# A change to a kernel

A Trainium2 kernel in Tile. Each change is traced through the code before it is run; then its result is given, and at the end why.

## The inputs

From the reference program:

~~~python
D_MODEL = 1024
BATCH = 1
SEQ = 256
DEPTH = 2
MLA_HEADS = 8
MLA_Q_RANK = 512
MLA_KV_RANK = 256
MLA_NOPE = 128
MLA_ROPE = 64
MLA_V = 128
ROPE_THETA = 10000.0
Q_BLOCK = 128
NSA_HEADS = 16
NSA_GROUPS = 4
NSA_DK = 96
NSA_DV = 64
CMP_LEN = 32
CMP_STRIDE = 16
SEL_BLOCK = 64
SEL_TOPN = 16
WINDOW = 512
NSA_Q_BLOCK = 64
N_BRANCH = 3
FORCE = 1e6
REL_BUCKETS = 32
REL_MAX_DIST = 128
D_FF = 2816
N_EXPERTS = 8
TOP_K = 2
D_FF_EXPERT = 3584
MOE_BLOCK = 256
LN_EPS = 1e-5
RMS_EPS = 1e-6
kernel_name = 'hybrid_mla_nsa_deepnorm_moe'
~~~

The reference program's inputs, by name, type and shape:

~~~text
x: float32 [1, 256, 1024]
mla_w_in: float32 [1, 1024, 832]
mla_q_norm: float32 [1, 512]
mla_w_q_up: float32 [1, 512, 1536]
mla_kv_norm: float32 [1, 256]
mla_w_kv_up: float32 [1, 256, 2048]
mla_w_out: float32 [1, 1024, 1024]
nsa_w_in: float32 [1, 1024, 3504]
nsa_cmp_pe_k: float32 [1, 32, 96]
nsa_cmp_w1_k: float32 [1, 32, 96, 96]
nsa_cmp_w2_k: float32 [1, 96, 96]
nsa_cmp_pe_v: float32 [1, 32, 64]
nsa_cmp_w1_v: float32 [1, 32, 64, 64]
nsa_cmp_w2_v: float32 [1, 64, 64]
nsa_w_out: float32 [1, 1024, 1024]
rel_bias: float32 [32, 16]
ffn_w_gate: float32 [1, 1024, 2816]
ffn_w_up: float32 [1, 1024, 2816]
ffn_w_down: float32 [1, 2816, 1024]
moe_w_router: float32 [1, 1024, 8]
moe_w_gate: float32 [1, 8, 1024, 3584]
moe_w_up: float32 [1, 8, 1024, 3584]
moe_w_down: float32 [1, 8, 3584, 1024]
ln_mix_g: float32 [2, 1024]
ln_mix_b: float32 [2, 1024]
ln_ffn_g: float32 [2, 1024]
ln_ffn_b: float32 [2, 1024]
~~~

## The kernel

This version passes the check below. Parts that the changes do not touch are left out, as marked.

~~~python
import math
from collections import deque
from contextlib import ExitStack
import concourse.bass as bass
import concourse.tile as tile
from concourse import mybir
F32 = mybir.dt.float32
F32R = mybir.dt.float32r
I32 = mybir.dt.int32
AF = mybir.ActivationFunctionType
ALU = mybir.AluOpType
AX = mybir.AxisListType
D = 1024
NEG = -1e30
ALPHA = math.sqrt(2.0)
LN_EPS = 1e-5
RMS_EPS = 1e-6
# ... lines 18 to 24 stand in the diff
    ctx = ExitStack()
    ctx.enter_context(tc.manual_schedule(engines={mybir.EngineType.PE}))
    man = ctx.enter_context(ExitStack())
    man.enter_context(tc.manual_schedule(engines={mybir.EngineType.DVE, mybir.EngineType.Activation, mybir.EngineType.Pool}))
    cp = ctx.enter_context(tc.tile_pool(name="const", bufs=1))
    st = ctx.enter_context(tc.tile_pool(name="stream", bufs=1))
    xp = ctx.enter_context(tc.tile_pool(name="xs", bufs=1))
    xo = ctx.enter_context(tc.tile_pool(name="xo", bufs=1))
    ps = ctx.enter_context(tc.tile_pool(name="ps", bufs=1, space=bass.MemoryType.PSUM))
    dp = ctx.enter_context(tc.tile_pool(name="dram", bufs=1, space=bass.MemoryType.DRAM))
    uid = [0]
    def nm(p):
        uid[0] += 1
        return f"{p}{uid[0]}"
    def f(ap):
        return ap.bitcast(F32)
    def pA():
        return ps.tile([128, 512], F32, tag="A", bufs=4, name=nm("pa"))
    def pB():
        return ps.tile([128, 512], F32, tag="B", bufs=2, name=nm("pb"))
    def pT():
        return ps.tile([128, 512], F32, tag="T", bufs=2, name=nm("pt"))
    HL, NR = 5, 5
    def slot(pool_, tag, bufs=1):
        return lambda: pool_.tile([128, 2048], F32, tag=tag, bufs=bufs, name=nm("raw"))
    s_raw = slot(st, "raw", NR)
    cyc = deque([s_raw])
    def load(src, shape, where=None):
        n = 1
        for s in shape:
            n *= s
        assert n <= 2048
# ... lines 57 to 80 left out
    def flush(n=99):
        for _ in range(min(n, len(los))):
            los.popleft()()
    free = deque(range(HL))
    def ring_half(z, n, dt=F32R):
        return st.tile([128, 1024], dt, tag=f"{z}{n}", bufs=1, name=nm(z))
    def split_half(raw, i, own=None, later=False, done=None, n_=None):
# ... lines 88 to 91 left out
        else:
            if n_ is None:
                free.rotate(-1)
                n_ = free[-1]
            hi, lo = ring_half("whi", n_), ring_half("wlo", n_)
        src = r[i]
        act.copy(hi[:, :h], src)
        def rest():
            (pool if later == "pool" else dve).tensor_tensor(lo[:, :h], src, f(hi[:, :h]), op=ALU.subtract)
            if done:
                done()
        los.append(rest)
        if later is not True:
            flush()
# ... lines 106 to 109 left out
        def w(k, c0=0, c1=None):
            return tuple(t[:, k % (na // 2), c0:nb if c1 is None else c1] for t in parts[k // (na // 2)])
# ... lines 112 to 114 left out
    class Chunk:
        def __init__(self, key, src, shape, uses, own, auto):
            self.key, self.src, self.shape, self.own, self.auto = key, src, shape, own, auto
            self.where, self.prev = None, []
            self.uses = [uses, uses]
            self.raw, self.parts, self.blocked = None, [None, None], own is not None
            self.whole = [False, False]
            self.plain, self.n = False, len(plan)
    cur = [0]
    plan, chunks, halves, ring, nload, last_in = [], {}, deque(), deque(), [0], {}
    places = {"raw": s_raw, "four": lambda: four()}
    for z in ("xna", "xnb", "lng", "xTh", "xTl"):
        places[z] = slot(xp, z)
    for z in ("s1", "s2", "x3Th", "x3Tl"):
        places[z] = lambda z=z: slot(ep, z)()
    places["xe"] = slot(xo, "xe", 2)
    for z in ("whi", "wlo"):
        places[z] = lambda z=z: ring_half(z, given[0], F32)
    def add(key, src, shape, uses, own=None, auto=True, where="raw", plain=False):
        c = Chunk(key, src, shape, uses, own, auto)
        c.plain = plain
        for z in dict.fromkeys(where) if isinstance(where, list) else [where]:
            q = last_in.setdefault(z, [])
            m = {"raw": NR, "four": 99, "xe": 2}.get(z, 1)
            if len(q) >= m:
                c.prev.append(q[-m])
            q.append(c)
        c.where = [places[z] for z in where] if isinstance(where, list) else places[where]
        plan.append(c)
        chunks[key] = c
        if not plain:
            halves.extend([(c, 0), (c, 1)])
    def fetch(c):
        assert all(z.whole[1] for z in c.prev), c.key
        c.raw = load(c.src() if callable(c.src) else c.src, c.shape, c.where)
    def loads():
        while nload[0] < len(plan):
            c = plan[nload[0]]
            if c.auto:
                if not all(z.whole[1] for z in c.prev):
# ... lines 155 to 157 left out
    def pump(n=1, later=False):
        for _ in range(n):
            if not halves:
                return
            c, i = halves[0]
            if c.raw is None or c.blocked or c.n > cur[0] + 5 and c.key[0][0] == "m" and len(c.key) > 3:
                return
            if c.own is None:
                if not free:
                    if ring[0][0].uses[ring[0][1]] > 0:
                        return
                    free.append(ring.popleft()[2])
                    if len(free) + len(ring) > ring_n[0]:
                        given.append(free.pop())
                        continue
                n_ = free.popleft()
                ring.append((c, i, n_))
            elif i == 0:
                c.own = c.own()
            halves.popleft()
            def done(c=c, i=i):
                c.whole[i] = True
                loads()
            c.parts[i] = split_half(c.raw, i, c.own, later, done, None if c.own else n_)
    def raw_of(*key):
        c = chunks[key]
        cur[0] = c.n
        assert c.plain and c.raw is not None, key
# ... lines 186 to 190 left out
    def used(*key):
        chunks[key].uses, chunks[key].whole = [0, 0], [True, True]
        loads()
    def get(*key):
# ... lines 195 to 197 left out
        def w(k, c0=0, c1=None):
            i = k // (na // 2)
            while c.parts[i] is None:
                m = len(halves)
                pump()
                assert len(halves) < m, (key, k, halves[0][0].key, ring[0][0].key if ring else None)
            if not c.whole[i]:
                flush()
            c.uses[i] -= 1
            assert c.uses[i] >= 0, key
            return tuple(t[:, k % (na // 2), c0:nb if c1 is None else c1] for t in c.parts[i])
        return w
    ring_n, given = [HL], []
    auto = [True]
    def mm3(o, l, r, first, last):
        lh, ll = l
        rh, rl = r
        pe.matmul(o, lh, rh, start=first, stop=False)
        pe.matmul(o, lh, rl, start=False, stop=False)
        pe.matmul(o, ll, rh, start=False, stop=last)
        if auto[0]:
            pump()
# ... lines 220 to 225 left out
    def fill(n):
        for _ in range(min(n, len(fq))):
            fq.popleft()()
# ... lines 229 to 246 left out
    def own_e():
        return [xo.tile([128, 2048], F32R, tag="xe", bufs=2, name=nm("woe")) for _ in range(2)]
    def own_m():
        return [ep.tile([128, 2048], F32R, tag=z, bufs=1, name=nm("wom")) for z in ("y", "s2")]
    for i in range(4):
        add(("win", i), wi[:, 2 * i:2 * i + 2, :], (2, 832), 7, where="raw" if i else ["xnb", "xe"])
# ... lines 253 to 262 left out
        add(("d", i), *rows(a["ffn_w_down"][0], i), 4, own)
    add_gu(0, own_f)
    add_gu(1, own_f)
    for i in range(2, NP):
        add_gu(i)
        add_d(i - 2, own_f if i == NP - 1 else None)
    add_d(NP - 2, own_f)
    add_d(NP - 1)
    add(("vs",), wn[:, :, 2560:2816], (8, 256), 8)
    for i in range(2):
        add(("vg", i), wn[:, 4 * i:4 * i + 4, 3200:3504], (4, 304), 4, None if i else own_e)
    ctile = {}
    cols = [("kc", 1536, 3), ("vc", 1920, 2), ("nq0", 0, 3), ("ks", 2176, 3), ("kw", 2816, 3)]
    cols += [(f"nq{g}", 384 * g, 3) for g in range(1, 4)]
    cols = [(k, c, c0 + 128 * c) for k, c0, n in cols for c in range(n)]
    for i in range(0, len(cols), 2):
        for j, (k, c, c0) in enumerate(cols[i:i + 2]):
            ctile[k, c] = i // 2, j
        add(("ct", i // 2), [wn[:, :, c0:c0 + 128] for _, _, c0 in cols[i:i + 2]], (16, 128), 8)
    if len(cols) % 2:
        c = plan[-1]
        c.uses[1], c.whole[1] = 0, True
        halves.pop()
    for kp in range(4):
        add(("no", kp), *rows(a["nsa_w_out"][0], kp), 4, own_x if kp == 1 else None,
            where=["xnb", "lng", "raw", "raw"][kp])
    order = [0]
    def widths(e):
        if e == 0:
# ... lines 292 to 298 stand in the diff
    def moe_src(key):
        k, e, j, i = key[:4]
        c0, wd = widths(e)[j]
        w = a[{"mg": "moe_w_gate", "mu": "moe_w_up", "md": "moe_w_down"}[k]][0]
        w = w[0] if e == 0 else w[bass.ds(order[e], 1)][0]
        if k == "md":
            if key[4:]:
                return w[c0:c0 + 512, i * 512:(i + 1) * 512].rearrange("(k p) n -> p k n", p=128)
            r0 = c0 + i * 256
            return w[r0:r0 + 256, :].rearrange("(k p) n -> p k n", p=128)
        m = 2 if wd == 1024 else 4
        return w.rearrange("(k p) n -> p k n", p=128)[:, m * i:m * i + m, c0:c0 + wd]
    def moe_keys():
        prev = None
        for e in range(E):
            for j, (c0, wd) in enumerate(widths(e)):
                for k in ("mg", "mu"):
                    yield from ((k, e, j, i) for i in range(wd // 256))
                if prev:
                    m = widths(prev[0])[prev[1]][1] // 256
                    yield from (("md", *prev, i) for i in ((0, 2, 1, 3) if m == 4 and prev[0] in PLAIN else range(m)))
                prev = e, j
        yield from (("md", *prev, i, 1) for i in range(2))
    first = [["four"] * 2] * 4 + ["raw"] * 5 + ["s1", "xe", "xTh", "xTl", "xna", "xe", "s2", "x3Tl", ["whi", "wlo"]]
    then = ["raw"] * 5 + ["s1", "xTh", "xTl", "xna", "s2", "x3Tl", ["whi", "wlo"]]
    keys = list(moe_keys())
    seq = first + then * 4 + (then + ["x3Th"]) * 30
    for n, key in enumerate(keys):
        where = seq[n]
        if n == len(keys) - 1 and not isinstance(where, list):
            where = seq[n + 1] if isinstance(seq[n + 1], list) else seq[n:n + 2]
        add(key, lambda key=key: moe_src(key), moe_shape(key), 4 if n < 4 else 2, own_m if n == 0 else None, auto=n >= len(first), where=where,
            plain=is_plain(key))
# ... lines 332 to 362 left out
    def evac2(hi, lo, src, hv=None):
        act.copy(hi, src)
        dve.tensor_tensor(lo, src, f(hi), op=ALU.subtract)
    def transpose_x(xn, xT, t, kk, bank=None):
        p = (bank or pT)()
        for i in range(4):
            k = 4 * kk + i
            pe.transpose(p[:, i * 128:(i + 1) * 128], xn[:, t, k * 128:(k + 1) * 128], ident)
        evac2(*(z[:, 4 * kk:4 * kk + 4, t * 128:(t + 1) * 128] for z in xT), p.rearrange("p (k n) -> p k n", k=4))
    def rpow(o, i):
        pool.tensor_tensor(o, i, nhalf.to_broadcast(list(i.shape)) if i.shape[-1] > 1 else nhalf, op=ALU.pow)
    H = [slice(0, 512), slice(512, 1024)]
# ... lines 375 to 378 left out
    def ln_square(sm, r, hf, scr):
        if hf == 0:
            dve.tensor_scalar(sm[:, 2:3], sm[:, 0:1], -2.0 / D, None, op0=ALU.mult)
        act.activation(scr, r[:, H[hf]], AF.Square, bias=sm[:, 2:3], accum_out=sm[:, 3 + hf:4 + hf])
# ... lines 383 to 385 left out
    def ln_rstd(sm):
        dve.tensor_scalar(sm[:, 7:8], sm[:, 3:4], sm[:, 4:5], 1.0 / D, op0=ALU.add, op1=ALU.mult)
        dve.tensor_scalar(sm[:, 7:8], sm[:, 7:8], sm[:, 6:7], LN_EPS, op0=ALU.subtract, op1=ALU.add)
        rpow(sm[:, 8:9], sm[:, 7:8])
    def ln_gain(sm, r, z, g, hf):
        dve.scalar_tensor_tensor(z[:, H[hf]], r[:, H[hf]], sm[:, 5:6], g[:, H[hf]], op0=ALU.add, op1=ALU.mult)
    def ln_out(sm, z, b, hf):
        dve.scalar_tensor_tensor(z[:, H[hf]], z[:, H[hf]], sm[:, 8:9], b[:, H[hf]], op0=ALU.mult, op1=ALU.add)
    def ln_tile(xr, hsrc, xn, t, g, b):
        r = xn[:, t, :]
        sm = ln_sums()
        def s1():
            scr = ln_scr()
            for i, c in enumerate(H):
# ... lines 400 to 414 left out
    for kk in range(2):
        for t in range(2):
            transpose_x(x0, xT, t, kk, pT if kk else pA)
        pump(1)
# ... lines 419 to 430 left out
    pump(2)
# ... lines 432 to 435 left out
    for j in (6, 0, 1, 2, 3, 4, 5):
        for k in (6, 7):
            latent(j, k)
        if j == 6:
            act.copy(krl, krp[:64, :256])
# ... lines 441 to 444 left out
        dve.scalar_tensor_tensor(lT[1][:, j, :], p, gq[:, j:j + 1], f(lT[0][:, j, :]), op0=ALU.mult, op1=ALU.subtract)
# ... lines 446 to 448 left out
    pump(3)
# ... lines 450 to 455 left out
    def q_rope(t):
# ... lines 457 to 459 left out
        pqr.append(p)
# ... lines 461 to 486 left out
    def rope_kT():
# ... lines 488 to 490 left out
        act.copy(krT, p[:, :256])
# ... lines 492 to 503 left out
    def rope_qT(t):
# ... lines 505 to 507 left out
        act.copy(qrT[:, :, t * 128:(t + 1) * 128], p.rearrange("p (c n) -> p c n", c=4))
# ... lines 509 to 538 left out
    act.copy(kr, p[:, :128].rearrange("p (t n) -> p t n", t=2))
# ... lines 540 to 549 left out
    pump(2)
# ... lines 551 to 554 left out
    act.copy(rbc, p.rearrange("p (q n) -> p q n", q=2))
    pq.append(go(1))
# ... lines 557 to 564 left out
    pump(2)
# ... lines 566 to 569 left out
    pump(2)
    g_ln, b_ln = bc_load(a["ln_mix_g"][0], a["ln_mix_b"][0])
    oT = tuple(xo.tile([128, 8, 256], F32R, tag="xe", bufs=2, name=nm("oT")) for _ in range(2))
# ... lines 573 to 598 left out
    def att_t(h):
        sm_, _ = aS.pop(h)
# ... lines 601 to 604 left out
        act.copy(pt_, p[:, :384])
        aS[h, 1] = pt_
    def att_v(h):
        pt_ = aS.pop((h, 1))
# ... lines 609 to 612 left out
    def accum(acc, t, w, lhs, kp, nk, kks=(0, 1)):
        if acc[t] is None:
            acc[t] = [pA(), pA()]
        for kk in kks:
            k = 2 * kp + kk
            for hf in range(2):
                mm3(acc[t][hf], lhs(k, t * 128, t * 128 + 128), w(kk, hf * 512, hf * 512 + 512), k == 0, k == nk - 1)
    acc = [None, None]
    def cut(pair):
        return lambda k, c0, c1: (pair[0][:, k, c0:c1], pair[1][:, k, c0:c1])
    def wo(t, kp, kks=(0, 1)):
        accum(acc, t, get("mo", kp), cut(oT), kp, 8, kks)
# ... lines 625 to 631 left out
    for h in range(8):
# ... lines 633 to 637 left out
        pump(2)
# ... lines 639 to 653 left out
    pump(2)
    wo(0, 3)
    L = [ln_tile(x0, acc[t], x1, t, g_ln, b_ln) for t in range(2)]
    now(L[0])
    wo(1, 2)
    pump(2, 'pool')
# ... lines 660 to 673 left out
    pump(1)
    now(L[1][2:])
    pump(1)
# ... lines 677 to 688 left out
    def nat_h(i, t):
        p = pn.pop((i, t))
# ... lines 691 to 694 left out
    def nat_T(i):
        hT = h_tiles()
        for t in range(2):
# ... lines 698 to 700 left out
            evac2(*(z[:, :, t * 128:(t + 1) * 128] for z in hT), p[:, :256].rearrange("p (c n) -> p c n", c=2))
        return hT
# ... lines 703 to 727 left out
    def ffn_gu(i):
        hT = h_tiles()
# ... lines 730 to 735 left out
        for c in range(2):
# ... lines 737 to 741 left out
            evac2(hT[0][:, c, :], hT[1][:, c, :], hh)
        return hT
    acc = [None, None]
    hTs = {}
    def dn(t, i):
        accum(acc, t, get("d", i), lambda k, c0, c1: tuple(z[:, k % 2, c0:c1] for z in hTs[i]), i, FF // 128)
    hTs[0] = nat_T(0)
    for i in range(2, NP):
# ... lines 750 to 755 left out
        if i == 4:
            p = pT()
            pe.matmul(p[:16, :384], rb, ohb, start=True, stop=True)
            act.copy(bv, p[:16, :384])
# ... lines 760 to 767 left out
    pump(5)
    L = [ln_tile(x1, acc[t], x2, t, g_ln, b_ln) for t in range(2)]
# ... lines 770 to 773 left out
    def dn_last(kk):
        accum(acc, 1, get("d", NP - 1), lambda k, c0, c1: tuple(z[:, k % 2, c0:c1] for z in hTs[NP - 1]), NP - 1,
              FF // 128, (kk,))
    dn_last(0)
    pump(1)
# ... lines 779 to 789 left out
    tp = ctx.enter_context(tc.tile_pool(name="four", bufs=1))
    def four(dt=F32):
        return tp.tile([128, 1024], dt, tag="four", bufs=4, name=nm("four"))
# ... lines 793 to 806 left out
    def t_tile(key, c, p, ks=range(8)):
# ... lines 808 to 810 left out
    def heads_T(key, put, scale=None, eng=None):
        S = {}
        def go(c, q):
# ... lines 814 to 818 left out
            while q == 3 and b < 128:
                h, ro = divmod(c * 128 + b, 96)
                n_ = min(96 - ro, 128 - b, {0: 128, 32: 32, 64: 64, 96: 32}[b], {0: 128, 32: 32, 64: 64}[ro])
                if eng is act or eng is None and c != 1:
                    act.activation(put(h)[ro:ro + n_, :], p[b:b + n_, :256], AF.Copy, scale=scale or 1.0)
                else:
                    dve.tensor_copy(put(h)[ro:ro + n_, :], p[b:b + n_, :256])
                b += n_
# ... lines 827 to 868 left out
    act.copy(wrs[:, :, 0:8], wr)
    dve.tensor_tensor(wrs[:, :, 8:16], wr, f(wrs[:, :, 0:8]), op=ALU.subtract)
# ... lines 871 to 878 left out
    act.copy(pek, p[:96, :32])
    act.copy(pev, p[:64, 32:64])
    w1k = [four()[:96, :768].rearrange("p (l e) -> p l e", l=8) for _ in range(4)]
# ... lines 882 to 895 left out
    def cmp_x(srcT, pe_t, dd, nc_):
        nl_ = 32 // nc_
        X = ce.tile([128, nl_, 4, 15], F32, name=nm("X"))
        for c in range(nc_):
            for g in range(4):
                base = srcT[:, g, :]
                win = bass.AP(tensor=base.tensor, offset=base.offset + c, ap=[base.ap[0], [nc_, nl_], [16, 15]])
# ... lines 903 to 905 left out
    def cmp_hidden(X, w1, dd, nc_, dst):
# ... lines 907 to 914 left out
        act.copy(h, p[:dd, :60])
# ... lines 916 to 940 left out
    act.copy(kcmpT[:, :, :15], p[:96, :60].rearrange("p (g n) -> p g n", g=4))
    T = [four().rearrange("p (h n) -> p h n", h=4) for _ in range(4)]
# ... lines 943 to 960 left out
    def cmp_s(g):
# ... lines 962 to 973 left out
        dve.tensor_tensor(s8, s8, m0[:, :, None].to_broadcast([128, 8, 16]), op=ALU.subtract)
        act.activation(s8, s8, AF.Exp)
        cS[g] = s, m
    def cmp_d(g):
        s, m = cS.pop(g)
# ... lines 979 to 988 left out
    def cmp_t(g):
# ... lines 990 to 993 left out
        act.copy(aC[g], p[:, :256])
# ... lines 995 to 1008 left out
    for i in range(4):
        act.copy(vcmp[32 * i:32 * i + 32, :, i, :], p[32 * i:32 * i + 32, :256].rearrange("p (g n) -> p g n", g=4))
# ... lines 1011 to 1019 left out
        m = lp.tile([128, 4], F32, tag="nm", bufs=4, name=nm("nm"))
# ... lines 1021 to 1033 left out
    def nsa_t(t, sm, eng):
# ... lines 1035 to 1040 left out
        (dve.tensor_copy if eng is dve else act.copy)(sT[:, :nb * 128], p[:, :nb * 128])
        return sT
    O, late = {}, []
    def nsa_v(g, i, t, sTs):
# ... lines 1045 to 1055 left out
        if i == 3:
            late.append((g, t))
    def nsa_o(g, t):
        k0 = 2 * (g % 2)
        evac2(*(z[:, k0:k0 + 2, t * 128:(t + 1) * 128] for z in oT[g // 2]),
              O.pop((g, t))[:, :256].rearrange("p (c n) -> p c n", c=2))
    def xe_tile(dt=F32R):
        return xo.tile([128, 2048], dt, tag="xe", bufs=2, name=nm("xe"))
    oT = []
    for _ in range(2):
        x = xe_tile()
        oT.append(tuple(z.rearrange("p (c n) -> p c n", c=4) for z in (x[:, :1024], x[:, 1024:])))
    acc = [None, None]
    def wo(t, kp, kks=(0, 1)):
        accum(acc, t, get("no", kp), lambda k, c0, c1: tuple(z[:, k % 4, c0:c1] for z in oT[k // 4]), kp, 8, kks)
# ... lines 1071 to 1075 left out
    for n in range(NS + LT):
        if n < NS:
            g, i, t = steps[n]
            if n % 8 == 0:
# ... lines 1080 to 1084 left out
                else:
                    chunks["no", 1].blocked = False
                    fq.extend([lambda t=t, kp=kp, kk=kk: wo(t, kp, (kk,)) for t, kp in ((0, 0), (0, 1), (0, 2))
                               for kk in range(2)])
# ... lines 1089 to 1091 left out
        if n in (0, 1, 5, 8, 11, 15, 16, 18, 19, 20, 21, 23, 24, 25, 26, 27, 28, 30, 31, 32, 33, 34, 35):
            pump(1, True)
# ... lines 1094 to 1105 left out
        if 0 <= n - LS < NS:
            aT[n - LS] = nsa_t(steps[n - LS][2], aS.pop(n - LS), dve if n in (1, 2, 4, 9, 10, 12, 17, 18, 20, 25, 26, 28, 33, 34, 36) else act)
        while late:
            nsa_o(*late.pop(0))
        if 0 <= n - LT < NS and (n - LT) % 2:
            nsa_v(*steps[n - LT], [aT.pop(n - LT - 1), aT.pop(n - LT)])
        flush()
    fill(99)
    while late:
        nsa_o(*late.pop(0))
    wo(1, 0, (0,))
    pump(2)
# ... lines 1118 to 1121 left out
    ep = el.enter_context(tc.tile_pool(name="moe", bufs=1))
# ... lines 1123 to 1125 left out
    def wmoe(*key):
        if key in chunks and any(chunks[key].uses):
            return get(*key)
        return wload(moe_src(key), moe_shape(key))
    pre(0, 1, 4, 5, 6, 7, 8, 9)
    chunks["mg", 0, 0, 0].blocked = False
    pump(1)
    pump(1, "pool")
    pump(1, True)
# ... lines 1135 to 1137 left out
    x3T = (ep.tile([128, 8, 256], F32R, tag="x3Th", name="x3Th"), ep.tile([128, 8, 256], F32R, tag="x3Tl", name="x3Tl"))
    lg = ep.tile([128, 2, 8], F32, name="lg")
    lgT = ep.tile([128, 2, 128], F32, tag="hTp", bufs=2, name="lgT").rearrange("p a b -> p (a b)")[:16]
    two = ep.tile([16, 8], F32, name="two")
    dve.tensor_tensor(two, ident[:16, 0:8], ident[:16, 8:16], op=ALU.add)
    sel = ep.tile([128, 2, 8], F32, name="sel")
    choice = ep.tile([128, 6, 8], F32, name="choice")
    posm, coef = choice[:, 0:2], choice[:, 2:4]
    cs = ep.tile([128, 2, 2], F32, name="cs")
    cmp = ep.tile([128, 2, 128], F32, tag="hTp", bufs=2, name="cmp")
    cmp = [cmp[:, i].rearrange("p (t e f) -> p t e f", t=2, e=8) for i in range(2)]
    L = [ln_tile(x2, acc[t], x3, t, g_ln, b_ln) for t in range(2)]
    now(L[0])
    flush()
# ... lines 1152 to 1154 left out
    pump(1, "pool")
# ... lines 1156 to 1160 left out
    pump(1, "pool")
# ... lines 1162 to 1170 left out
    def logits():
# ... lines 1172 to 1178 left out
        act.copy(lgT, q)
    def logits_T():
        p = pT()
        for t in range(2):
            pe.matmul(p[:, t * 8:t * 8 + 8], lgT[:, t * 128:t * 128 + 128], two, start=True, stop=True)
        dve.tensor_copy(lg, p[:, :16].rearrange("p (t e) -> p t e", t=2))
    def choose():
# ... lines 1186 to 1195 left out
        dve.tensor_tensor(coef, lg, cs[:, 0, :, None].to_broadcast([128, 2, 8]), op=ALU.subtract)
# ... lines 1197 to 1206 left out
    ordered = ep.tile([128, 6, 8], F32, name="ordered")
    most = ordered[0:1, 0, 0:1]
    ordi = ep.tile([1, 24], I32, name="ordi")
    fold = ep.tile([128, 8], F32, name="fold")
    upper = ep.tile([128, 128], F32, name="upper")
    dve.tensor_scalar(upper, iota[:, :128], 64.0, -64.0, op0=ALU.is_ge, op1=ALU.mult)
    shift = ep.tile([128, 64], F32R, name="shift")
    act.copy(shift, ident[:, 64:128])
    cnti = ep.tile([1, 2], I32, name="cnti")
# ... lines 1216 to 1230 left out
    def arrange():
        w = four()
        key, rank = w[:, 0:8], w[:, 8:16]
        gt, at = (w[:, i:i + 64].rearrange("p (a b) -> p a b", a=8) for i in (64, 128))
        z = w[:, 256:640].rearrange("p (q a b) -> p q a b", q=6, a=8)
        dve.scalar_tensor_tensor(key, cnt, 8.0, tie, op0=ALU.mult, op1=ALU.add)
# ... lines 1237 to 1239 left out
        dve.tensor_tensor(at, rank[:, None, :].to_broadcast([128, 8, 8]),
                          turn[:, :, None].to_broadcast([128, 8, 8]), op=ALU.is_equal)
        dve.tensor_tensor(z, choice[:, :, None, :].to_broadcast([128, 6, 8, 8]),
                          at[:, None].to_broadcast([128, 6, 8, 8]), op=ALU.mult)
        dve.tensor_reduce(ordered, z, axis=AX.X, op=ALU.add)
        dve.tensor_scalar(fold, ordered[:, 4], 64.5, None, op0=ALU.is_lt)
        dve.tensor_tensor(key[0:1], fold[0:1], power[0:1], op=ALU.mult)
        dve.tensor_reduce(rank[0:1, 0:1], key[0:1], axis=AX.X, op=ALU.add)
        dve.tensor_copy(ordi[:, :16].rearrange("p (a b) -> p a b", a=2), ordered[0:1, 4:6])
        dve.tensor_copy(ordi[:, 16:17], rank[0:1, 0:1])
        by[0] = ordered
        val = nc.values_load_multi_w_load_instructions
        order.extend(val(ordi[0:1, 9:16], engines=[mybir.EngineType.SP], min_val=0, max_val=7)[1])
    def small_ones():
        return nc.values_load_multi_w_load_instructions(ordi[0:1, 16:17], engines=[mybir.EngineType.PE], min_val=0,
                                                        max_val=255)[1][0]
    def dense(p, t, w, kh):
        for k in range(4):
            kk = 4 * kh + k
            mm3(p, sl(x3T, slice(None), kk, slice(t * 128, t * 128 + 128)), w(k), kk == 0, kk == 7)
    def gather(e, base):
        G = {"n": None, "plain": e in PLAIN and base == 0}
        def onehot():
            oh = ep.tile([128, 2, 128], F32R, tag="oh", bufs=2, name=nm("oh"))
            ohT = ep.tile([128, 2, 128], F32R, tag="ohT", bufs=2, name=nm("ohT"))
            slot_of = iota[:, base:base + 128]
            if base == 0:
                slot_of = ep.tile([128, 128], F32, tag="slot", bufs=1, name=nm("slot"))
                dve.scalar_tensor_tensor(slot_of, upper, fold[:, e:e + 1], iota[:, :128], op0=ALU.mult, op1=ALU.add)
# ... lines 1269 to 1275 stand in the diff
        def tokens(kk, i0):
            if i0 == 0:
                S["p"] = pT()
            p = S["p"]
            for i in range(i0, i0 + 2):
                k = 4 * kk + i
                for t in range(2):
                    pe.matmul(p[:, i * 128:(i + 1) * 128], x3[:, t, k * 128:(k + 1) * 128], f(G["oh"][:, t, :]),
                              start=t == 0, stop=t == 1)
            if i0 and G["plain"]:
                act.copy(G["xe"][:, 4 * kk:4 * kk + 4, 0:128], p.rearrange("p (k n) -> p k n", k=4))
            elif i0:
                evac2(*(G["xe"][:, 4 * kk:4 * kk + 4, q:q + 128] for q in (0, 128)), p.rearrange("p (k n) -> p k n", k=4))
        def onehot_T():
            p = pT()
            for t in range(2):
                pe.transpose(p[:, t * 128:(t + 1) * 128], f(G["oh"][:, t, :]), ident)
            act.copy(G["ohT"], p[:, :256].rearrange("p (t n) -> p t n", t=2))
        return G, [onehot] + [lambda kk=kk, i0=i0: tokens(kk, i0) for kk in range(2) for i0 in (0, 2)] + [onehot_T]
    def hid(pg, pu):
        sh = four()
        sg, hh = sh[:, :512], sh[:, 512:]
# ... lines 1298 to 1314 stand in the diff
            return
        with tc.If(is_big(n)) as b:
# ... lines 1317 to 1323 stand in the diff
                for c in range(4):
                    pe.transpose(p[:, c * 128:(c + 1) * 128], hh[:, c * 128:(c + 1) * 128], ident)
        def twice():
            for p, hh in zip(ps_, hs):
                for c in range(4):
# ... lines 1329 to 1335 stand in the diff
        def full():
            for p, hh in zip(ps_, hs):
                for c in range(4):
                    pe.transpose(p[:, c * 128:(c + 1) * 128], hh[:, c * 128:(c + 1) * 128], ident)
        def both():
            for c in range(m):
                pe.transpose(ps_[0][:, c * 128:(c + 1) * 128], hs[0][:, c * 128:(c + 1) * 128], ident)
            blank(ps_[1] if len(hs) > 1 else ps_[0][:, 256:])
        big_or_small(n, full, both)
        hT = four()
        for i, (p, eng) in enumerate(zip(ps_, (act.copy, dve.tensor_copy))):
            eng(hT[:, i * 512:(i + 1) * 512], p)
        return [hT[:, c * 128:(c + 1) * 128] for c in range(4 * len(hs))]
    def blank(o):
        n = o.shape[-1]
        mm(o, low[:, 0:128], low[:, 0:n], True, True)
    def hid_G(G):
        p = pT()
        for c in range(4):
            for t in range(2):
# ... lines 1356 to 1362 stand in the diff
    def dense_u(t, kh):
        dense(pu[t], t, get("mu", 0, 0, kh), kh)
    hds = []
    def hidden(t):
        hh = hid(pg[t], pu[t])
        hd = four(F32R)
        hds.append((hd[:, :512], hd[:, 512:]))
        evac2(*hds[t], hh)
    if not tap:
        L[1][0]()
    dense_g(0, 0)
    if not tap:
        now(L[1][1:])
    pump(1)
    dense_g(0, 1)
    transpose_x(x3, x3T, 1, 0)
    transpose_x(x3, x3T, 1, 1)
    pump(1)
    pre(13, 14)
    g_ln, b_ln = bc_load(a["ln_ffn_g"][1], a["ln_ffn_b"][1])
    dense_u(0, 0)
    logits()
    dense_g(1, 0)
    y = ep.tile([128, 2, D], F32, tag="y", name="y")
    pre(15)
    pump(1)
    logits_T()
    choose()
    dense_g(1, 1)
    pump(1)
    slots()
    weigh()
    G0, th = gather(0, 0)
    th[0]()
    dense_u(0, 1)
    scale(0)
    hidden(0)
    scale(1)
    dense_u(1, 0)
    pump(1)
    dense_u(1, 1)
    hidden(1)
    pre(16)
# ... lines 1406 to 1415 stand in the diff
    count0 = nc.values_load_multi_w_load_instructions(cnti[0:1, 0:1], engines=[mybir.EngineType.PE], min_val=0,
                                                      max_val=256)[1][0]
    def is_big(n):
        return n[0] > 64 if n[1] is None else (n[0] & n[1]) < 1
# ... lines 1420 to 1426 stand in the diff
    def passes(n, todo, post=None):
        def three():
            for o, x, (rh, rl), first, last in todo:
                mm(o, x[:, 0:128], rh, first, False)
                mm(o, x[:, 0:128], rl, False, False)
                mm(o, x[:, 128:256], rh, False, last)
        def two():
            for o, x, (rh, rl), first, last in todo:
                mm(o, x[:, 64:192], rh, first, False)
                mm(o[:64], x[:, 0:64], rl, False, last)
            whole(post)
        big_or_small(n, three, two)
    def mm(o, l, r, first, last):
        pe.matmul(o, l, r, start=first, stop=last, skip_group_check=True)
    def whole(p):
        if p is not None:
            mm(p[:64], shift, low, False, True)
    fixes, fixing = deque(), [None]
    def fix():
        if fixes and fixing[0] is None:
            fixing[0] = fixes.popleft()
            act.copy(low[64:128], fixing[0][64:128])
    def fixed():
        p, fixing[0] = fixing[0], None
        return p
    def rest(n=4):
        if auto[0]:
            pump(n)
    def raws(*key):
        if key in chunks and any(chunks[key].uses):
            return raw_of(*key)
        return by_row(load(moe_src(key), moe_shape(key)))
    def done_with(*ks):
        for key in ks:
            if key in chunks and any(chunks[key].uses):
                used(*key)
    def ffn(which, e, j, G, hold=False):
# ... lines 1464 to 1466 left out
        for i in range(wd // 256):
            key = which, e, j, i
            w = wmoe(*key)
            kept(key, 1)
            passes(n, [(o, G["xe"][:, m * i + kk, :], w(kk, h * 512, h * 512 + 512), m * i + kk == 0, m * i + kk == 7)
                       for kk in range(m) for h, o in enumerate(b)], fixed())
            kept(key, -1)
# ... lines 1474 to 1482 left out
    def ffn_plain(which, e, j, G):
        wd, x = widths(e)[j][1], G["xe"]
        b = [pA() for _ in range(wd // 512)]
        hw, nc_ = wd // 2, wd // 256
        for i in range(0, nc_, 2):
            ks = [(which, e, j, i + q) for q in range(2)]
            w = [z for key in ks for z in raws(*key)]
            k0 = 0 if nc_ == 2 else 2 * i
            def one():
                for k, z in enumerate(w, k0):
                    for h, o in enumerate(b):
                        mm(o, x[:, k, 0:128], z[:, h * 512:h * 512 + 512], k == 0, k == 7)
            def two():
                for k, z in enumerate(w, k0):
                    for q in range(2):
                        mm(b[0][64 * q:64 * q + 64, 0:hw], x[:, k, 0:64], z[:, q * hw:(q + 1) * hw], k == 0, k == 7)
                if i == nc_ - 2:
                    blank(b[1] if len(b) > 1 else b[0][:, hw:])
            big_or_small(G["n"], one, two)
            done_with(*ks)
            rest()
            fill(4)
        return b
    def down(e, j, hT, acc, G, between=lambda i: None):
        wd, n = widths(e)[j][1], G["n"]
        last_j = j == len(widths(e)) - 1
        if G["plain"]:
            half = wd // 256
            for i in range(max(1, wd // 512)):
                ks = [("md", e, j, i), ("md", e, j, i + 2)] if wd == 1024 else [("md", e, j, 0), ("md", e, j, 1)]
                w = [z for key in ks for z in raws(*key)]
                ts = [2 * i, 2 * i + 1] if wd == 1024 else [0, 1]
                if wd == 512 and i:
                    break
                last = last_j and (wd == 512 or i == 1)
                def one():
                    for q in range(2):
                        for r, t in enumerate(ts):
                            for hf in range(2):
                                mm(acc[hf], hT[t + half * q], w[2 * q + r][:, H[hf]], j == 0 and t + q == 0,
                                   last and q == 1 and r == 1)
                def two():
# ... lines 1525 to 1532 stand in the diff
                between(i)
            return
        m = wd // 256
        for i in range(m):
# ... lines 1537 to 1562 stand in the diff
    def down_tail(e, j, hT, acc, i, G):
        key = "md", e, j, i, 1
        w = raws(*key)
        for t in range(2):
            def one():
                for q in range(2):
                    mm(acc[i], hT[t + 2 * q], w[t + 2 * q], False, t == 1 and q == 1)
            def two():
                for q in range(2):
                    mm(acc[i][64 * q:64 * q + 64], hT[t][:, 64 * q:64 * q + 64], w[t + 2 * q], False, t == 1)
            big_or_small(G["n"], one, two)
            fill(2)
        done_with(key)
    def outs(acc, hf):
        oo = four(F32R)
        oo = oo[:, :512], oo[:, 512:]
        evac2(*oo, acc[hf])
        return oo
    def scatter(e, oo, ohT, hf, t, sums=None):
        c = slice(hf * 512, hf * 512 + 512)
        p = pT()
        pe.matmul(p, ohT[:, t, :], oo[hf][0], start=True, stop=False)
        pe.matmul(p, ohT[:, t, :], oo[hf][1], start=False, stop=True)
        dve.scalar_tensor_tensor(y[:, t, c], p, by[0][:, 2 + t, e:e + 1], y[:, t, c], op0=ALU.mult, op1=ALU.add,
# ... lines 1587 to 1593 stand in the diff
        for n, (e, base) in enumerate(todo):
            nxt = None
            for j in range(4):
                if prev is not None and prev[:2] == (e, j):
                    continue
                last = n == len(todo) - 1 and j == 3
                if G["plain"]:
                    g = ffn_plain("mg", e, j, G)
                else:
                    g = ffn("mg", e, j, G)
                if prev is not None:
                    phT = prev[3]()
                if j == 1 and len(order) == 1:
                    arrange()
                if j == 1 and n > 0:
                    fq.extend([lambda hf=hf, t=t, a=pend: scatter(*a, hf, t) for hf in range(2) for t in range(2)])
                if j == 2 and n + 1 < len(todo):
                    if not small:
                        small.append(small_ones())
                    nxt["n"] = small[0], 1 << todo[n + 1][0]
                    fq.extend(th[1:])
                u = ffn_plain("mu", e, j, G) if G["plain"] else ffn("mu", e, j, G, last)
                fill(99)
                auto[0] = bool(halves)
                hT = None
                if prev is not None:
                    pe_, pj, pG = prev[:3]
                    if pj == 0:
                        acc = [pB(), pB()]
                    if pe_ != e or G["plain"]:
                        while fixes or fixing[0] is not None:
                            fix()
                            with tc.If(is_small(G["n"])):
                                whole(fixed())
                        hT = hidden_of(g, u, G, e)
                        down(pe_, pj, phT, acc, pG)
                    else:
                        def between(i):
                            nonlocal hT
                            if hT is None and not fixes and fixing[0] is None:
                                hT = hidden_of(g, u, G, e)
                        down(pe_, pj, phT, acc, pG, between)
                    if pj == 3:
                        pend = (pe_, [outs(acc, hf) for hf in range(2)], pG["ohT"])
                else:
                    hT = hidden_of(g, u, G, e)
                prev = (e, j, G, hT)
# ... lines 1641 to 1643 left out
            if nxt is not None:
                G = nxt
        oo = []
        hT = hT()
        if end is not None:
            end(lambda hf: down_tail(e, 3, hT, acc, hf, G), lambda hf: oo.append(outs(acc, hf)),
                lambda hf, t, sums: scatter(e, oo, G["ohT"], hf, t, sums))
            return
        down(e, 3, hT, acc, G)
        for hf in range(2):
            oo.append(outs(acc, hf))
        for hf in range(2):
# ... lines 1656 to 1662 left out
    def n_out(t, hf, z):
        ln_out(sums[t], z[:, t, :], b_ln, hf)
        sp.dma_start(out[0, t * 128:(t + 1) * 128, H[hf]], z[:, t, H[hf]])
# ... lines 1666 to 1696 left out
    assert not halves and all(c.uses == [0, 0] for c in plan)
    man.close()
    free.clear()
    free.extend(z for z in range(HL) if z not in given)
    vmax = nc.values_load(cnti[0:1, 1:2], min_val=0, max_val=256)
    with tc.If(vmax > 128):
# ... lines 1703 to 1708 left out
        for t in range(2):
            for hf in range(2):
                dve.tensor_reduce(sums[t][:, hf:hf + 1], y[:, t, H[hf]], axis=AX.X, op=ALU.add)
# ... lines 1712 to 1719 left out
def constants():
# ... lines 1721 to 1741 left out
    assert packed.shape[1] == sum(n for _, n in CONST_COLS)
# ... lines 1743 to 1761 left out
    data = {n: _np.ascontiguousarray(inputs[n]) for n in _INS}
# ... lines 1763 to 1772 left out
~~~

## The check

Each version is built for the chip and then run in the instruction-level simulator with its race detector on. The run must end, and the outputs must be finite and agree with the reference within bounds. A version can fail by a data race, a semaphore race, a deadlock, NaN or inf, wrong values, a read of memory that it has not written, or a refusal by the build. The simulator fills memory that was never written with NaN and refuses most reads of bytes that still belong to an earlier tile. Tile gives a tile its slot at its first write; tiles of one tag take their slots in the order in which the code first writes them, while other ready work may be reordered; a deadlock over slots is found when the kernel is built.

## Change 1, to the kernel above

~~~diff
--- before.py
+++ after.py
@@ -18,7 +18,7 @@
 E = 8
 FE = 3584
 FF = 2816
-PLAIN = 2, 4, 6, 7
+PLAIN = 0, 2, 4, 6, 7
 def body(tc, a, out, tap=None, upto=9):
     nc = tc.nc
     pe, act, dve, pool, sp = nc.tensor, nc.scalar, nc.vector, nc.gpsimd, nc.sync
@@ -292,7 +292,7 @@
             return [(0, 512), (512, 1024), (1536, 1024), (2560, 1024)]
         return [(0, 1024), (1024, 1024), (2048, 1024), (3072, 512)]
     def is_plain(key):
-        return key[1] in PLAIN or key[0] == "md" and key[1] == 0 and key[3] % 2 == 1
+        return key[1] in PLAIN and (key[0] == "md" or key[1:3] != (0, 0))
     def moe_shape(key):
         c0, wd = widths(key[1])[key[2]]
         return (2, 1024) if key[0] == "md" and not key[4:] or key[0] != "md" and wd == 1024 else (4, 512)
@@ -1269,7 +1269,7 @@
             for t in range(2):
                 dve.tensor_scalar(oh[:, t, :], slot_of, by[0][:, t, e:e + 1], None, op0=ALU.is_equal)
             G["oh"], G["ohT"] = oh, ohT
-            x = ep.tile([128, 2048], F32R, tag="x3Th", bufs=1, name=nm("xe")) if (e, base) == (0, 0) else (
+            x = ep.tile([128, 2048], F32, tag="x3Th", bufs=1, name=nm("xe")) if (e, base) == (0, 0) else (
                 xe_tile(F32 if G["plain"] else F32R))
             G["xe"] = x.rearrange("p (k n) -> p k n", k=8)
         S = {}
@@ -1298,17 +1298,12 @@
         act.activation(sg, pg, AF.Silu)
         dve.tensor_tensor(hh, sg, pu, op=ALU.mult)
         return hh
-    def hT_evac(p, e):
+    def hT_evac(p):
         p = p.rearrange("p (c n) -> p c n", c=4)
-        m = 2 if e == 0 else 4
         hT = four(F32R).rearrange("p (c n) -> p c n", c=4)
-        act.copy(hT[:, :m, :128], p[:, :m])
-        as_is = None
-        if m == 2:
-            as_is = ep.tile([128, 2, 128], F32, tag="hTp", bufs=2, name=nm("hTp"))
-            act.copy(as_is, p[:, m:])
-        dve.tensor_tensor(hT[:, :m, 128:], p[:, :m], f(hT[:, :m, :128]), op=ALU.subtract)
-        return [hT[:, c] if c < m else as_is[:, c - m] for c in range(4)]
+        act.copy(hT[:, :, :128], p)
+        dve.tensor_tensor(hT[:, :, 128:], p, f(hT[:, :, :128]), op=ALU.subtract)
+        return [hT[:, c] for c in range(4)]
     def big_or_small(n, big, small):
         if n is None:
             big()
@@ -1317,7 +1312,7 @@
             big()
         with b.Else():
             small()
-    def hid_T(hs, n, e):
+    def hid_T(hs, n):
         ps_ = [pT() for _ in hs]
         def full():
             for p, hh in zip(ps_, hs):
@@ -1329,7 +1324,7 @@
                     for o in (c * 128, c * 128 + 64):
                         pe.transpose(p[:, o:o + 64], hh[0:64, c * 128:(c + 1) * 128], ident[0:64, 0:64])
         big_or_small(n, full, twice)
-        return [t for p in ps_ for t in hT_evac(p, e)]
+        return [t for p in ps_ for t in hT_evac(p)]
     def hid_T_plain(hs, n):
         ps_ = [pT() for _ in hs]
         m = len(hs) * 2
@@ -1356,7 +1351,9 @@
                 for q in range(2):
                     pe.matmul(p[:, c * 128:(c + 1) * 128], hds[t][q][:, c * 128:(c + 1) * 128], G["oh"][:, t, :],
                               start=t == 0 and q == 0, stop=t == 1 and q == 1)
-        return hT_evac(p, 0)
+        hT = four()[:, :512]
+        act.copy(hT, p)
+        return [hT[:, c * 128:(c + 1) * 128] for c in range(4)]
     pg, pu = [pA(), pA()], [pA(), pA()]
     def dense_g(t, kh):
         dense(pg[t], t, get("mg", 0, 0, kh), kh)
@@ -1406,10 +1403,14 @@
     now(th[1:5])
     pump(1)
     hT0 = hid_G(G0)
-    pump(1)
+    flush()
+    while ring:
+        c, i, n_ = ring.popleft()
+        assert c.uses[i] == 0
+        free.append(n_)
     ring_n[0] -= 1
+    given.append(free.pop())
     th[5]()
-    pump(1)
     pre(17)
     loads()
     auto[0] = True
@@ -1420,7 +1421,7 @@
     def is_small(n):
         return n[0] < 65 if n[1] is None else (n[0] & n[1]) > 0
     low = xp.tile([128, 512], F32R, tag="lnsc", bufs=1, name="low")
-    pool.memset(f(low[0:64]), 0.0)
+    pool.memset(f(low), 0.0)
     def kept(key, d):
         if key in chunks:
             chunks[key].uses = [u + d for u in chunks[key].uses]
@@ -1525,8 +1526,9 @@
                     for r, t in enumerate(ts):
                         for hf in range(2):
                             for q in range(2):
-                                mm(acc[hf][64 * q:64 * q + 64], hT[t][:, 64 * q:64 * q + 64], w[2 * q + r][:, H[hf]],
-                                   j == 0 and t == 0, last and r == 1)
+                                h = hT[t + half * q][:, 0:64] if (e, j) == (0, 0) else hT[t][:, 64 * q:64 * q + 64]
+                                mm(acc[hf][64 * q:64 * q + 64], h, w[2 * q + r][:, H[hf]], j == 0 and t == 0,
+                                   last and r == 1)
                 big_or_small(n, one, two)
                 done_with(*ks)
                 rest()
@@ -1537,26 +1539,11 @@
             key = "md", e, j, i
             ts = hT[2 * i], hT[2 * i + 1]
             first, last = j == 0 and i == 0, last_j and i == m - 1
-            if e == 0 and is_plain(key):
-                w = raws(*key)
-                def one():
-                    for kk in range(2):
-                        for hf in range(2):
-                            mm(acc[hf], ts[kk], w[kk][:, H[hf]], False, last and kk == 1)
-                def two():
-                    for hf in range(2):
-                        for q in range(2):
-                            mm(acc[hf][64 * q:64 * q + 64], ts[q][:, 0:64], w[q][:, H[hf]], False, last)
-                    whole(post)
-                post = fixed()
-                big_or_small(n, one, two)
-                done_with(key)
-            else:
-                w = wmoe(*key)
-                kept(key, 1)
-                passes(n, [(acc[hf], ts[kk], w(kk, hf * 512, hf * 512 + 512), first and kk == 0, last and kk == 1)
-                           for kk in range(2) for hf in range(2)], fixed())
-                kept(key, -1)
+            w = wmoe(*key)
+            kept(key, 1)
+            passes(n, [(acc[hf], ts[kk], w(kk, hf * 512, hf * 512 + 512), first and kk == 0, last and kk == 1)
+                       for kk in range(2) for hf in range(2)], fixed())
+            kept(key, -1)
             rest()
             fix()
             between(i)
@@ -1587,7 +1574,7 @@
                                  accum_out=sums[t][:, hf:hf + 1] if sums is not None else None)
     def hidden_of(b, u, G, e):
         hs = [hid(g, z) for g, z in zip(b, u)]
-        return lambda: hid_T_plain(hs, G["n"]) if G["plain"] else hid_T(hs, G["n"], e)
+        return lambda: hid_T_plain(hs, G["n"]) if G["plain"] else hid_T(hs, G["n"])
     def run(todo, G, prev, end=None):
         pend = None
         small = []
~~~

### Trace

1. Hunks in order.
- `PLAIN` gains 0: `gather(0, 0)` now sets `G["plain"]`, so expert 0 runs through `ffn_plain`, the plain branch of `down` and `hid_T_plain`.
- `is_plain`: all `md` keys of expert 0 are plain, and its `mg`/`mu` keys except j = 0.
- `x` under tag `x3Th` for (0, 0) becomes F32, shape [128, 2048].
- `hT_evac` loses `e` and the `hTp` tile `as_is`; all four blocks are split into hi and lo.
- `hid_T` loses `e` (two hunks).
- `hid_G` ends with a ScalarE copy of PSUM `p` (tag T) into `four()[:, :512]`.
- Two `pump(1)` go; the ring is flushed and emptied, and one ring number moves to `given`.
- `pool.memset` covers all 128 partitions of `low` (tag `lnsc`).
- Plain `down`, `two()`: the stationary operand for (e, j) = (0, 0) is `hT[t + half * q][:, 0:64]`.
- The mixed branch for e == 0 in the non-plain `down` is removed.
- `hidden_of` drops `e` in the call.

2. Key plan. Expert 0 has widths 512, 1024, 1024, 1024. The keys are n = 0..3 `mg`/`mu` (0,0,0..1), 4..11 `mg`/`mu` j = 1, 12..13 `md` (0,0,0..1), 14..17 `mg` j = 2. `key[1:3] != (0, 0)` keeps 0..3 split, so `get("mg", 0, 0, kh)` in `dense_g` still has halves. For m == 4 the `md` order becomes (0, 2, 1, 3), and plain `down` reads `ks` = (i, i + 2): (0,2), then (1,3). Load order equals use order.

3. Do plain chunks hold raw slots too long? A split chunk freed its slot at `done`; a plain one frees it at `used`. `ffn_plain` needs two chunks at once. Keys 4..8 sit in the five `raw` slots, 9..16 in distinct places. Keys 18..22 return to `raw` with `prev` = 4..8, released by `done_with(*ks)` during j = 1, before `mu` j = 2 asks for them. `loads()` runs inside `used`, so `raw_of`'s assert `c.raw is not None` holds. The release is traced after the reading matmuls. The body of `pre` is left out.

4. Ring hunk: can `assert c.uses[i] == 0` fail? The ring holds only halves of keys 1..3 and older ones (key 0 has `own_m`). `dense_g` and `dense_u` each run for t = 0, 1 and kh = 0, 1 before this point; `w(k)` for k = 0..3 with na = 4 takes 2 uses per half per call, 2 calls give 4, equal to the `4 if n < 4` grant. All are 0. After the loop `free` holds 5 numbers; `ring_n` becomes 4, `free.pop()` leaves 4 and `given` has one entry. Key 17 has `where` `["whi", "wlo"]` and needs `given[0]`: `given.append` precedes `pre(17)`. The first non-plain key left is expert 1's, held back by `c.n > cur[0] + 5`, so the removed pumps had no half to split and would not have reached the old `given.append` in `pump`; the explicit line replaces it. Later `if not free` with `ring[0]` sees 4 entries, and 1 + 3 > 4 is false, so no second number is given.

5. `x` as F32. `tokens` with `G["plain"]` writes `G["xe"][:, 4*kk:4*kk+4, 0:128]` for kk = 0, 1, so k = 0..7, columns 0:128. `ffn_plain` reads `x[:, k, 0:128]` or `0:64`. Columns 128:256 stay unwritten and have no reader, since `ffn` and `passes` are not reached with this G. Operands are F32 against F32 raw weights. Size is 8192 bytes as before. `now(th[1:5])` follows the last `dense_u(1, 1)`, the last reader of `x3T`.

6. `hid_G`. The matmuls write `p[:, c*128:(c+1)*128]` for c = 0..3, the whole bank, each group starting with `start=t == 0 and q == 0` and finishing before the next. `act.copy(hT, p)` moves [128, 512] F32 from PSUM to SBUF, legal for ScalarE. Columns 512:1024 of the tile are never read. One `four` tile is taken, as `hT_evac` did. Its neighbours on ScalarE are the `tokens` copies and the copy in `onehot_T`, on other tiles.

7. `down(0, 0)`: wd = 512, half = 2, `ts` = [0, 1], `w` has 4 rows of 128. `one()` pairs `hT[t + 2q]` with `w[2q + r]`, r = t: indices 0,1,2,3 match; start only at t + q == 0. `two()` uses `hT[t + 2q][:, 0:64]` with the same `w`, writing partitions 64q..64q+63. Start at t == 0 is set for both q; the Trainium skill, "PSUM — Partial Sum Buffer", states that the first matmul clears bits only on the quadrants it writes, so q = 1 (quadrants 2, 3) does not disturb q = 0. Upper partitions carry the partial sum of chunks 2, 3 for tokens 0..63.

8. Are those halves summed? In `onehot`, `slot_of = upper * fold + iota`, with `upper` = -64 for columns ≥ 64, so with fold = 1 columns 64..127 of `oh` repeat 0..63 and `scatter` through `ohT` adds both partition halves. `G0`'s `onehot` runs before `arrange()` writes `fold`; the earlier writer of `fold` lies in left-out lines 1216 to 1230. The diff does not move `th[0]()`, and the removed `two()` relied on the same fold. With j ≥ 1, `hT[t][:, 64q:64q+64]` comes from `hid_T_plain`: `ffn_plain.two()` puts hidden half q on partitions 64q, and the transposes in `both()` for c < m = 4 give t = 0..3, paired with `w` from chunks (i, i + 2): t = 2, q = 1 meets chunk 3 row 0, hidden 768 = 512 + 256. Correct.

9. `blank` and `low`. `low` lies in `lnsc`, the earlier scratch slot. Before, `fix()` wrote `low[64:128]` during expert 0's `ffn`. Now `blank(b[1])` in `ffn_plain("mg", 0, 1)` reads `low[:, 0:128]` and `low[:, 0:512]` on all partitions before any `fix()`. `pool.memset(f(low), 0.0)` precedes `run` and writes them all under the name `low`, giving zeros; Silu(0)·0 is finite. Later `fix()` overwrites only 64:128, leaving 0:64 zero for `whole`.

10. `four` and PSUM slots for expert 0, trips j = 1, 2, 3. `four` has 4 buffers. j = 1: `hT0` live, `hidden_of` takes two, `down` frees `hT0`. j = 2: `phT` takes the next slot after `hT0`'s predecessor; order hT0, hs, hs, phT, then hs reuses `hT0`'s slot (dead) and the first old hs (read by the transposes already). The same holds at j = 3 and at expert 1, j = 0, where `pe_ != e`. `arrange()` adds one short-lived tile at j = 1, before hs. Banks A: g two, u two, 4 in all, released by `hid`.

11. Removed branch. Expert 0 with base 0 is plain; with base 128 in the overflow block it is not, and takes `wmoe` and `hid_T` with four split blocks of 256 columns, which `passes` reads as 0:128 and 128:256. Consistent. The removed `fixed()` had no pending fix, as plain `ffn` queues none.

12. Weighing. No fault follows from the printed lines. The riskiest new access is `blank` reading `low[64:128]` before any `fix()`, closed by `pool.memset(f(low), 0.0)`; next is key 17's `given[0]`, closed by `given.append(free.pop())`. Residual risk lies in build-time asserts and slot order in left-out lines. The version is expected to pass.

Verdict before the run: it passes the check (chance of passing: 77 in 100).

### Result

The version passed the check.

## Why change 1 passed

A near version read memory that it had not written, or went out of bounds:

~~~text
RuntimeError: Attempt to read data for sbuf tensor low_5490 (id: 672) accessed memory that's potentially conflicting with
  - lnsc802_5215 (line 378, 
~~~

From that version to this one:

~~~diff
--- before.py
+++ after.py
@@ -1422,5 +1422,5 @@
         return n[0] < 65 if n[1] is None else (n[0] & n[1]) > 0
     low = xp.tile([128, 512], F32R, tag="lnsc", bufs=1, name="low")
-    pool.memset(f(low[0:64]), 0.0)
+    pool.memset(f(low), 0.0)
     def kept(key, d):
         if key in chunks:
~~~

The weak place is `low`, which takes the single `lnsc` slot after the layer-norm scratch. `blank` runs `mm(o, low[:, 0:128], low[:, 0:n], True, True)` and so reads all 128 partitions.

In the kernel before the change, the memset covered only `low[0:64]`. Expert 0 was not plain, and `act.copy(low[64:128], ...)` in `fix()` presumably wrote the upper half before the first plain expert reached `blank`. The queuing of those fixes is not printed.

With 0 in `PLAIN`, expert 0 runs `ffn_plain`, which calls no `fix()`. In its small branch `blank(b[1] ...)` comes at j = 1, i = 2, before any write to partitions 64:128. `pool.memset(f(low), 0.0)` precedes it and writes every partition under the name `low`.

The near version differs only in keeping `low[0:64]`. Its message names a read of `low_5490` in conflict with `lnsc802_5215`, the earlier tile of that slot. The reader is not named; it is likely this `blank`.

The rule is the simulator's, as the message applies it: for most reads, a tile's bytes must be written under that tile before they are read. The small branches of plain `down` do not appear to use the blanked output, so harm from the near version on a chip is unclear (not run).

The trace in hindsight. The forecast was right. Step 9 decided it, naming `blank`'s read of `low[64:128]` and the wider memset; the near version's message confirms that risk.

False or loose details:
- Step 3, "9..16 in distinct places": loose; keys 10 and 14 share the tag `"xe"`, which has two slots.
- Step 3, keys 18..22 "before `mu` j = 2 asks": only 18..21 are `mu`; 22 is `md` (0, 1, 0).
- Step 10, "order hT0, hs, hs, phT": `arrange()`'s tile comes second, so `phT` is the fifth tile, not the fourth.
- Step 11, "The removed `fixed()` had no pending fix": this holds at most for the new path. The removed branch ran when expert 0's `ffn` was not plain, and step 9 itself has `fix()` at work there.

Steps 3 (`pre`), 8 (first writer of `fold`), 9 (old fix queuing) and 11 (overflow block) rested on left-out lines. The pass settles the build-time asserts and slot order.

To carry over. When a change moves a stage onto another code path, list the tiles that path reads in full and check that each partition is written under the tile's own name first. A partial memset may have depended on a write that only the old path made early enough.
